# A change to a kernel

A Trainium2 kernel in Tile. Each change is traced through the code before it is run; then its result is given, and at the end why.

## The inputs

From the reference program:

~~~python
D_MODEL = 1024
BATCH = 1
SEQ = 512
DEPTH = 1
DEC_BATCH = 1
DEC_SEQ = 512
PAST_LEN = 128
N_MEM = 256
EPS = 1e-6
S5_WIDTH = D_MODEL // 2
S5_GROUP = 16
S5_GROUPS = S5_WIDTH // S5_GROUP
S5_STATE = 64
DIFF_HEADS = 4
DIFF_DH = D_MODEL // 16
DIFF_VDH = 2 * DIFF_DH
DIFF_QK_WIDTH = 2 * DIFF_HEADS * DIFF_DH
DIFF_WIDTH = DIFF_HEADS * DIFF_VDH
X_HEADS = 4
X_DH = D_MODEL // 8
X_WIDTH = X_HEADS * X_DH
BRANCH_WIDTH = D_MODEL // 2
N_BRANCH = 3
D_FF = -(-8 * D_MODEL // (3 * 256)) * 256
ROPE_THETA = 500000.0
ROPE_DIM = DIFF_DH // 4
Q_BLOCK = 128
IN_SPLITS = (S5_WIDTH,
             S5_WIDTH + DIFF_QK_WIDTH,
             S5_WIDTH + 2 * DIFF_QK_WIDTH,
             S5_WIDTH + 2 * DIFF_QK_WIDTH + DIFF_WIDTH,
             S5_WIDTH + 2 * DIFF_QK_WIDTH + DIFF_WIDTH + X_WIDTH)
IN_COLS = IN_SPLITS[-1] + N_BRANCH * D_MODEL
kernel_name = 'hybrid_s5_diffattn_memory_encoder'
~~~

The reference program's inputs, by name, type and shape:

~~~text
x_prompt: float32 [1, 512, 1024]
x_sample: float32 [1, 512, 1024]
mem_prompt: float32 [1, 256, 1024]
mem_sample: float32 [1, 256, 1024]
norm_mix: float32 [1, 1024]
norm_mem: float32 [1, 1024]
w_in: float32 [1, 1024, 5632]
s5_lambda_re: float32 [1, 2, 32, 64]
s5_lambda_im: float32 [1, 2, 32, 64]
s5_log_step: float32 [1, 2, 32]
s5_b_re: float32 [1, 2, 32, 64, 16]
s5_b_im: float32 [1, 2, 32, 64, 16]
s5_c_re: float32 [1, 2, 32, 16, 64]
s5_c_im: float32 [1, 2, 32, 16, 64]
s5_d: float32 [1, 512]
s5_w_glu: float32 [1, 512, 512]
s5_b_glu: float32 [1, 512]
diff_lambda_q1: float32 [1, 64]
diff_lambda_k1: float32 [1, 64]
diff_lambda_q2: float32 [1, 64]
diff_lambda_k2: float32 [1, 64]
diff_subln: float32 [1, 128]
w_mem_kv: float32 [1, 1024, 1024]
w_up: float32 [1, 3, 512, 1024]
w_out: float32 [1, 1024, 1024]
norm_ffn: float32 [1, 1024]
w_ffn_in: float32 [1, 1024, 5632]
w_ffn_out: float32 [1, 2816, 1024]
norm_final: float32 [1024]
~~~

## The kernel

This version passes the check below. Parts that the changes do not touch are left out, as marked.

~~~python
import math
from contextlib import ExitStack, contextmanager
import numpy as np
import concourse.bass as bass
import concourse.tile as tile
from concourse import mybir
from concourse._compat import with_exitstack
F32 = mybir.dt.float32
F32R = mybir.dt.float32r
I32 = mybir.dt.int32
AF = mybir.ActivationFunctionType
ALU = mybir.AluOpType
AX = mybir.AxisListType
PSUM = bass.MemoryType.PSUM
DRAM = bass.MemoryType.DRAM
P = 128
L = 512
DM = 1024
KD = DM // P
NS = 2
NT = NS * L
EPS = 1e-6
NMEM = 256
FF = 2816
KFF = FF // P
T = 8
NC = L // T
# ... lines 28 to 44 stand in the diff
    wp = ctx.enter_context(tc.tile_pool(name="wp", bufs=2))
    rp = ctx.enter_context(tc.tile_pool(name="rp", bufs=2))
    V.memset(rp.tile([P, 184], F32, name="pad_c", bufs=1), 0.0)
    pools = {}
    def open_tags(es, side=None, **tags):
        for tag, n in tags.items():
            pools[tag] = es.enter_context(tc.tile_pool(name=tag, bufs=n, side=side, reuse_waits="tile"))
    def open_banks(**tags):
        bank_es.close()
        for tag, n in tags.items():
            pools[tag] = bank_es.enter_context(tc.tile_pool(name=tag, bufs=n, space=PSUM, reuse_waits="tile"))
    bank_es = ExitStack()
    open_tags(ctx, ld=4)
    xp_es, phase = ExitStack(), ExitStack()
    open_tags(xp_es, side="right", xp=2 * KD)
    drp = ctx.enter_context(tc.tile_pool(name="drp", bufs=1, space=DRAM))
    def slot(tag, shape=(P, NT), dt=F32, name="sl"):
        return pools[tag].tile(list(shape), dt, tag=tag, name=name)
    def bank(tag="mm"):
        return pools[tag].tile([P, 512], F32, tag=tag, name="bk" + tag)
    def aux():
        return bank("tr")
    ident = cst.tile([P, P], F32, name="ident")
    nc.sync.dma_start(ident, a["ident"])
    vec = cst.tile([P, N_VEC], F32, name="vec")
# ... lines 70 to 72 left out
    V.memset(cst.tile([P, 8], F32, name="pad_l"), 0.0)
    epsc = cst.tile([P, 1], F32, name="epsc")
    S.activation(out=epsc, in_=onec[:, 0:1], func=AF.Copy, scale=EPS)
# ... lines 76 to 78 left out
    def split(hi, lo, src, scale=None):
        if scale is None:
            h = S.copy(hi, src)
            l_ = V.tensor_tensor(out=lo, in0=src, in1=hi.bitcast(F32), op=ALU.subtract)
        else:
            h = S.activation(out=hi, in_=src, func=AF.Copy, scale=scale)
            l_ = V.scalar_tensor_tensor(out=lo, in0=src, scalar=scale, in1=hi.bitcast(F32), op0=ALU.mult, op1=ALU.subtract)
        return h, l_
    last_w = last_s = None
    def weight(src, n=DM, tag=None):
        nonlocal last_w, last_s
        wf = wp.tile([P, DM], F32, tag="wf", name="wf")
        last_w = nc.sync.dma_start(wf[:, :n], src)
        wh, wl = (slot(tag, dt=F32R, name=n_) if tag else wp.tile([P, DM], F32R, tag=n_, name=n_) for n_ in ("wh", "wl"))
        last_s = split(wh[:, :n], wl[:, :n], wf[:, :n])
        return wh, wl
    last_mm = None
    def mm3(outs, wh, wl, xs, k, nk):
        nonlocal last_mm
        ws = slice(k * P, (k + 1) * P)
        for s, (xh, xl) in enumerate(xs):
            PE.matmul(outs[s], wh[:, ws], xh, start=(k == 0), stop=False)
            PE.matmul(outs[s], wh[:, ws], xl, start=False, stop=False)
        for s, (xh, xl) in enumerate(xs):
            last_mm = PE.matmul(outs[s], wl[:, ws], xh, start=False, stop=(k == nk - 1))
    def proj(src, hi, lo, nk=KD, seqs=(0, 1)):
        wh, wl = weight(src, nk * P)
        outs = []
        for s in seqs:
            cs = slice(s * L, (s + 1) * L)
            outs.append(bank())
            for k in range(nk):
                mm3(outs[-1:], wh, wl, [(hi[k][:, cs], lo[k][:, cs])], k, nk)
        return outs
    def sum_sq(acc, x_, first, n=L, eng=PO):
        if first:
            S.square(acc[:, :n], x_)
        else:
            sq = rp.tile([P, L], F32, tag="nsq", name="nsq", bufs=2)
            S.square(sq[:, :n], x_)
            eng.tensor_tensor(out=acc[:, :n], in0=acc[:, :n], in1=sq[:, :n], op=ALU.add)
    def new_acc():
        return rp.tile([P, L], F32, tag="acc", name="acc", bufs=2)
    def rstd(acc, n, nt=4):
        ss = aux()
# ... lines 124 to 132 stand in the diff
            PE.transpose(bc[:, t * P : (t + 1) * P], rs[:, t : t + 1].broadcast_to([P, P]), ident)
        return rs, bc
    open_banks(mm=4, tr=4)
    bD = drp.tile([3, 4, P, NT], F32, name="bD")
    gD = drp.tile([24, P, NT], F32, name="gD")
    mD = drp.tile([4, P, 2, L], F32, name="mD")
    yD = drp.tile([512, T, NS, NC], F32, name="yD")
    uD = drp.tile([512, T, NS, NC], F32, name="uD")
    kx = Ctx()
    kx.__dict__.update(tc=tc, nc=nc, a=a, slot=slot, open_tags=open_tags, aux=aux, drp=drp, ident=ident, vcol=vcol, uD=uD, yD=yD)
    s5 = s5_gen(kx)
    next(s5)
    xh = [slot("xp", dt=F32R, name=f"xh{k}") for k in range(KD)]
    xl = [slot("xp", dt=F32R, name=f"xl{k}") for k in range(KD)]
    mh = [slot("mem", [P, 2, L], F32R, f"mh{i}") for i in range(4)]
    ml = [slot("it" if i else "mem", [P, 2, L], F32R, f"ml{i}") for i in range(4)]
    def mem_part(i):
        mt_ = slot("ld", [P, 2, L], name="mt")
        nc.sync.dma_start(mt_, a["memT"][:, 2 * i : 2 * i + 2, :])
        for j in range(2):
            split(mh[i][:, j, :], ml[i][:, j, :], mt_[:, j, :], scale=vcol("norm_mem", 2 * i + j))
    def sums(src, tag="wb", ss=None, ts=range(4)):
        if ss is None:
            ss = rp.tile([P, 4], F32, tag="ss", name="ss", bufs=3)
        for t in ts:
            tk = slot(tag, [P, DM], name="tk")
            nc.sync.dma_start(tk, src[t])
            S.activation(out=tk, in_=tk, func=AF.Square, accum_out=ss[:, t : t + 1])
        return ss
    xt = [slot("su", [P, KD, L], name="xt0"), [slot("wb", [P, 2, L], name="xt1") for _ in range(4)]]
    xt = [[xt[0][:, k] for k in range(KD)], [xt[1][k // 2][:, k % 2] for k in range(KD)], xt[0], xt[1]]
    def x_load(s, ts=range(4)):
        for i in ts:
            nc.sync.dma_start(xt[2][:, 2 * i : 2 * i + 2] if s == 0 else xt[3][i], a["xT"][s, :, 2 * i : 2 * i + 2, :])
    def x_norm(s, bc, ks):
        cs = slice(s * L, (s + 1) * L)
        for k in ks:
            x_ = xt[s][k]
            V.scalar_tensor_tensor(out=x_, in0=x_, scalar=vcol("norm_mix", k), in1=bc, op0=ALU.mult, op1=ALU.mult)
            S.copy(xh[k][:, cs], x_)
            V.tensor_tensor(out=xl[k][:, cs], in0=x_, in1=xh[k].bitcast(F32)[:, cs], op=ALU.subtract)
    mhk = [mh[i // 2][:, i % 2, :] for i in range(KD)]
    mlk = [ml[i // 2][:, i % 2, :] for i in range(KD)]
    mf = None
    def mem_k(h, w):
        nonlocal mf
        o = aux()
        for i in range(KD):
            mm3([o], *w, [(mhk[i], mlk[i])], i, KD)
        if h % 2 == 0:
            mf = slot("ld", [P, 2, L], name="mf")
        S.copy(mf[:, h % 2], o)
        return mf
    ob = []
    def mem_v(c, w):
        wh, wl = w
        if c == 0:
            ob.extend(bank() for _ in range(4))
        for kk in range(2):
            kt = 2 * c + kk
            wsl = slice(kk * L, kk * L + L)
            for i in range(4):
                tk = slice(i * P, (i + 1) * P)
                PE.matmul(ob[i], mhk[kt][:, tk], wh[:, wsl], start=(kt == 0), stop=False)
                PE.matmul(ob[i], mhk[kt][:, tk], wl[:, wsl], start=False, stop=False)
                PE.matmul(ob[i], mlk[kt][:, tk], wh[:, wsl], start=False, stop=(kt == KD - 1))
    def queued():
        return tc.issue_after(last_w.ins)
    @contextmanager
    def yielding(sp):
        with tc.issue_after(sp[0].ins), tc.issue_after(sp[1].ins):
            yield
    mem_part(0)
    mw = [weight(a["w_mk"][0])]
    for i in range(1, 4):
        mem_part(i)
    mw.append(weight(a["w_mk"][1]))
    with queued():
        next(s5)
        ss0 = sums(a["xN"][0], ts=range(3))
    mem_k(0, mw[0])
    mw.append(weight(a["w_mk"][2]))
    with queued():
        sums(a["xN"][0], ss=ss0, ts=(3,))
        x_load(0, range(2))
    mf0 = mem_k(1, mw[1])
    mw.append(weight(a["w_mk"][3]))
    with queued():
        x_load(0, range(2, 4))
        ss1 = sums(a["xN"][1], ts=range(1))
    _, bc = factor(ss0, DM)
# ... lines 224 to 235 left out
    with yielding(last_s):
        x_norm(0, bc, range(6, 8))
        _, bc = factor(ss1, DM)
        x_norm(1, bc, range(2))
    mem_v(0, mw[4])
    mw.append(weight(a["w_mv"][2]))
    with yielding(last_s):
        x_norm(1, bc, range(2, 6))
    s5_from = last_s
    mem_v(1, mw[5])
    mw.append(weight(a["w_mv"][3]))
# ... lines 247 to 249 left out
    with yielding(last_s):
        x_norm(1, bc, range(6, 8))
    mem_v(2, mw[6])
    mem_v(3, mw[7])
    for s in range(NS):
        mf = slot("ld", [P, 2, L], name="mf")
        for j in range(2):
            S.copy(mf[:, j], ob[2 * s + j])
        nc.sync.dma_start(mD[2 + s], mf)
    uw = [weight(a["w_in"][t]) for t in range(2)]
    with tc.issue_after(s5_from[0].ins):
        next(s5)
    def x_of(k, s):
        return xh[k][:, s * L : (s + 1) * L], xl[k][:, s * L : (s + 1) * L]
    for t2 in range(2):
        if t2:
            uw = [weight(a["w_in"][2 + t]) for t in range(2)]
        us = [slot("ld", [P, T, NS, NC], name="ut") for _ in range(2)]
        for s in range(NS):
            for t in range(2):
                o = bank()
                for k in range(KD):
                    mm3([o], *uw[t], [x_of(k, s)], k, KD)
                S.copy(us[t][:, :, s, :], o.rearrange("p (j c) -> p j c", c=NC))
        for t in range(2):
            nc.sync.dma_start(uD[(2 * t2 + t) * P : (2 * t2 + t + 1) * P], us[t])
    todo = iter(range(24))
    def behind():
        return tc.issue_after(last_mm.ins)
    def gates(n):
        for _ in range(n):
            t = next(todo)
            o = proj(a["w_in"][20 + t], xh, xl)
            gt = slot("ld", name="gt")
            for s in range(NS):
                cs = slice(s * L, (s + 1) * L)
                S.activation(out=gt[:, cs], in_=o[s], func=AF.Tanh, scale=0.5)
            nc.sync.dma_start(gD[t], gt)
    next(s5)
    gates(NG[0])
    next(s5)
    gates(NG[1])
    with behind():
        next(s5)
    next(s5, None)
    open_tags(phase, zt=2, zy=4, zs=8)
# ... lines 296 to 298 left out
    for t in range(4):
        ut, yt = slot("zt", [P, T, NS, NC], name="zu"), slot("zy", [P, T, NS, NC], name="zy")
        nc.sync.dma_start(ut, uD[t * P : (t + 1) * P])
        nc.sync.dma_start(yt, yD[t * P : (t + 1) * P])
        V.scalar_tensor_tensor(out=yt, in0=ut, scalar=vcol("s5_d", t), in1=yt, op0=ALU.mult, op1=ALU.add)
        S.square(ut, yt)
        V.tensor_scalar(out=ut, in0=ut, scalar1=0.044715, scalar2=1.0, op0=ALU.mult, op1=ALU.add)
        V.tensor_tensor(out=ut, in0=ut, in1=yt, op=ALU.mult)
        S.activation(out=ut, in_=ut, func=AF.Tanh, scale=math.sqrt(2.0 / math.pi))
        V.scalar_tensor_tensor(out=yt, in0=ut, scalar=1.0, in1=yt, op0=ALU.add, op1=ALU.mult)
        for s in range(NS):
            split(*(z_[t][:, s * L : (s + 1) * L].rearrange("p (j c) -> p j c", j=T) for z_ in (zh, zl)), yt[:, :, s, :], scale=0.5)
        zs.append(yt)
    gates(NG[2])
    with behind():
        mrs = cst.tile([P, 4], F32, name="mrs")
        mbc = cst.tile([P, L], F32, name="mbc")
        rs_, bc = factor(sums(a["memN"], "ld"), DM)
        V.tensor_copy(mrs, rs_)
        S.copy(mbc, bc)
    bh = rp.tile([P, 4], F32, tag="bh", name="bh")
    V.tensor_scalar_mul(bh, vec[:, VEC["s5_b_glu"][0] : VEC["s5_b_glu"][0] + 4], 0.5)
    for t in range(4):
        o = proj(a["w_glu"][t], zh, zl, 4)
        sg = slot("zt", name="sg")
        for s in range(NS):
            S.activation(out=sg[:, s * L : (s + 1) * L], in_=o[s], func=AF.Tanh, scale=0.5, bias=bh[:, t : t + 1])
        for s in range(NS):
            g_ = sg[:, s * L : (s + 1) * L].rearrange("p (j c) -> p j c", j=T)
# ... lines 328 to 341 stand in the diff
    ves, mes = ExitStack(), ExitStack()
    open_tags(ves, v=4)
    open_tags(phase, mkv=8)
    lp = mes.enter_context(tc.tile_pool(name="lam", bufs=1, reuse_waits="tile"))
    lv = lp.tile([P, 4, 64], F32, tag="lv", name="lv", bufs=1)
    nc.sync.dma_start(lv, a["lamv"])
    V.tensor_tensor(out=lv[:, 0:2, :], in0=lv[:, 0:2, :], in1=lv[:, 2:4, :], op=ALU.mult)
    ld = lp.tile([P, 2], F32, tag="ld", name="ld", bufs=1)
    V.tensor_reduce(out=ld, in_=lv[:, 0:2, :], axis=AX.X, op=ALU.add)
    le = exp_small(nc, lp, ld, 2)
    nlam = cst.tile([P, 1], F32, name="nlam")
    V.tensor_scalar(out=nlam, in0=le[:, 1:2], scalar1=1.0, scalar2=-LAMBDA_INIT, op0=ALU.mult, op1=ALU.add)
    V.tensor_tensor(out=nlam, in0=nlam, in1=le[:, 0:1], op=ALU.subtract)
    g04 = cst.tile([P, 1], F32, name="g04")
    V.tensor_scalar_mul(g04, vcol("diff_subln"), 0.5 * (1.0 - LAMBDA_INIT))
    mkh, mkl, mvh, mvl = [], [], [], []
    for i in range(4):
        th, tl = slot("mkv", [P, 2, L], F32R, "mkvh"), slot("mkv", [P, 2, L], F32R, "mkvl")
        mt_ = slot("ld", [P, 2, L], name="mt")
        nc.sync.dma_start(mt_, mD[i])
        if i < 2:
            V.tensor_tensor(out=mt_, in0=mt_, in1=mbc.unsqueeze(1).broadcast_to([P, 2, L]), op=ALU.mult)
            split(th, tl, mt_)
        else:
            for j in range(2):
                split(th[:, j], tl[:, j], mt_[:, j], scale=mrs[:, 2 * i - 4 + j : 2 * i - 3 + j])
        if i < 2:
            mkh += [th[:, 0], th[:, 1]]
            mkl += [tl[:, 0], tl[:, 1]]
        else:
            mvh.append(th)
            mvl.append(tl)
    mes.close()
    open_banks(mm=2, sc=3, tr=2, oo=1)
    open_tags(phase, xT=4)
    xa = phase.enter_context(tc.tile_pool(name="xa", bufs=2, reuse_waits="tile"))
    xcol = phase.enter_context(tc.tile_pool(name="xcol", bufs=2, reuse_waits="tile"))
    res_ = ExitStack()
    rpp = res_.enter_context(tc.tile_pool(name="rope", bufs=1, side="right", reuse_waits="tile"))
    rope = []
    for nm in ("c", "s"):
# ... lines 383 to 433 stand in the diff
                PE.matmul(oo, mvh[s][:, j, hs], pTh[:, j, :], start=(j == 0), stop=False)
                PE.matmul(oo, mvh[s][:, j, hs], pTl[:, j, :], start=False, stop=False)
                PE.matmul(oo, mvl[s][:, j, hs], pTh[:, j, :], start=False, stop=(j == 1))
# ... lines 437 to 459 stand in the diff
                if is_q:
                    S.activation(out=m_[own, cs], in_=t1[own], func=AF.Copy, scale=0.125)
                    V.scalar_tensor_tensor(out=m_[other, cs], in0=t1[own], scalar=0.125, in1=m_[own, cs].bitcast(F32),
                                           op0=ALU.mult, op1=ALU.subtract)
                else:
                    S.copy(m_[own, cs], t1[own])
# ... lines 466 to 513 stand in the diff
        bh_ = [slot(tags[t], [P, NT], F32R, f"yh{t}") for t in range(4)]
        bl_ = [slot(tags[t], [P, NT], F32R, f"yl{t}") for t in range(4)]
        for t in range(4):
            yt = slot("ld", name="yt")
# ... lines 518 to 575 stand in the diff
    open_tags(tes, side="right", th0=2, tl0=2)
    ses = ExitStack()
    open_tags(ses, side="right", x1=4, xr=2, ts=1)
    x1D = drp.tile([KD, P, NT], F32, name="x1D")
    x1 = {}
    accs = [new_acc() for _ in range(NS)]
    def out_tile(m, s, w):
        cs = slice(s * L, (s + 1) * L)
        xr = slot("xr", [P, L], name="xr")
        nc.sync.dma_start(xr, a["xT"][s, :, m, :])
        ps = bank()
        for k in range(KD):
            mm3([ps], w[0], w[1], [(mgh[k][:, cs], mgl[k][:, cs])], k, KD)
        V.tensor_tensor(out=x1[m][:, cs], in0=ps, in1=xr, op=ALU.add)
        nc.sync.dma_start(x1D[m, :, cs], x1[m][:, cs])
        sum_sq(accs[s], x1[m][:, cs], m == 0)
    def operands(i):
        xa_, xb_ = x1[i], x1[i + 4]
        S.activation(out=xa_, in_=xa_, func=AF.Copy, scale=vcol("norm_ffn", i))
        V.tensor_scalar_mul(xb_, xb_, vcol("norm_ffn", i + 4))
        b11, b12, b21, b22 = xa_[:, 0:L], xa_[:, L:NT], xb_[:, 0:L], xb_[:, L:NT]
        t_ = slot("ts", [P, 4, L], name="ts")
        V.tensor_tensor(out=t_[:, 0], in0=b12, in1=b11, op=ALU.subtract)
        PO.tensor_tensor(out=t_[:, 2], in0=b22, in1=b12, op=ALU.subtract)
        V.tensor_tensor(out=t_[:, 1], in0=b22, in1=t_[:, 0], op=ALU.subtract)
        V.tensor_tensor(out=t_[:, 3], in0=b21, in1=t_[:, 1], op=ALU.subtract)
        j = i // 2
        th, tl = slot(f"th{j}", [P, 7, L], F32R, "th"), slot(f"tl{j}", [P, 7, L], F32R, "tl")
        split(th[:, 0], tl[:, 0], b11)
        split(th[:, 1:3].rearrange("p a n -> p (a n)"), tl[:, 1:3].rearrange("p a n -> p (a n)"), xb_)
        split(th[:, 3:5], tl[:, 3:5], t_[:, 0:2])
        split(th[:, 5:7], tl[:, 5:7], t_[:, 2:4])
        return th, tl
    H = 4 * P
    def weights4(i):
        a1, a2 = (wp.tile([P, DM], F32, tag="wf", name="wf") for _ in range(2))
        nc.sync.dma_start(a1, a["w_fg"][i])
        nc.sync.dma_start(a2, a["w_fu"][i])
        res = {}
        def sp(pool, src, sfx, *names):
            n = len(names) * H
            wh, wl = (pool.tile([P, DM], F32R, tag=t_ + sfx, name=t_, bufs=2) for t_ in ("wh", "wl"))
            split(wh[:, :n], wl[:, :n], src)
            for j, nm in enumerate(names):
                res[nm] = (wh[:, j * H : (j + 1) * H], wl[:, j * H : (j + 1) * H])
        sp(wp, a1, "", "A11", "A12")
        sp(wp, a2[:, H:], "", "A22")
        yield res
        s12, s34 = (slot("ws", name="ws") for _ in range(2))
        PO.tensor_tensor(out=s12[:, :H], in0=a2[:, :H], in1=a2[:, H:], op=ALU.add)
        PO.tensor_tensor(out=s12[:, H:], in0=s12[:, :H], in1=a1[:, :H], op=ALU.subtract)
        PO.tensor_tensor(out=s34[:, H:], in0=a1[:, H:], in1=s12[:, H:], op=ALU.subtract)
        PO.tensor_tensor(out=s34[:, :H], in0=a1[:, :H], in1=a2[:, :H], op=ALU.subtract)
        yield
        sp(ap2, s12, "s", "S1", "S2")
        sp(ap2, s34, "s", "S3", "S4")
        yield
    ops = []
    for i in range(3):
        for m in (i, i + 4):
            x1[m] = slot("x1", name=f"x1_{m}")
            w = weight(a["w_out"][m])
            for s in range(NS):
                out_tile(m, s, w)
        if i < 2:
            ops.append(operands(i))
    x1[3], x1[7] = slot("x1", name="x1_3"), slot("x1", name="x1_7")
    ws = [weight(a["w_out"][m]) for m in (3, 7)]
    for s in range(NS):
        for m, w in zip((3, 7), ws):
            out_tile(m, s, w)
    phase.close()
    open_tags(phase, th1=2, tl1=2, ws=2)
    w0 = weights4(0)
    res0 = next(w0)
    next(w0)
    ops.append(operands(2))
    ops.append(operands(3))
    ses.close()
    ap2 = phase.enter_context(tc.tile_pool(name="ffn", bufs=1, reuse_waits="tile"))
    next(w0)
    aD = [drp.tile([P, NT], F32, name=f"aD{i}") for i in range(KFF)]
    def product(ps, w, o, ks=range(4)):
        wh, wl = w
        for k in ks:
            th, tl = ops[k]
            ws_ = slice(k * P, (k + 1) * P)
            PE.matmul(ps, wh[:, ws_], th[:, o], start=(k == 0), stop=False)
            PE.matmul(ps, wh[:, ws_], tl[:, o], start=False, stop=False)
            PE.matmul(ps, wl[:, ws_], th[:, o], start=False, stop=(k == 3))
    SEVEN = (("A11", 0), ("S2", 4), ("A12", 1), ("S3", 5), ("S1", 3), ("A22", 6), ("S4", 2))
    def products(i, w):
        if i == 0:
            ps = [bank() for _ in range(6)]
# ... lines 670 to 674 left out
            last = bank()
            product(last, w["S4"], 2)
            yield last
        elif i == KFF - 1:
            ps = [bank() for _ in range(6)] + [aux()]
# ... lines 680 to 683 left out
        else:
            for nm, o in SEVEN:
                p_ = bank()
                product(p_, w[nm], o)
                yield p_
    for i in range(KFF):
# ... lines 690 to 695 left out
        def summed(tag, p_, other, bufs=1):
# ... lines 697 to 699 left out
        ps = products(i, w)
        p0 = next(ps)
        if i == 0:
            for s in range(NS):
                _, bc = rstd(accs[s], DM)
# ... lines 705 to 716 left out
        for s, gf, up in ((0, gf0, up0), (1, gf1, up1)):
            cs = slice(s * L, (s + 1) * L)
# ... lines 719 to 726 left out
    open_tags(phase, yo=4)
    aes = ExitStack()
    open_tags(aes, side="right", aa=14, ab=14)
    y, y2 = [], []
    def final(acc, c0, n):
        cs = slice(c0, c0 + n)
        _, bc = rstd(acc, DM, n // P)
# ... lines 734 to 739 left out
    for bi, nb in enumerate(FBLK):
# ... lines 741 to 748 left out
        last, kept = bi == len(FBLK) - 1, {}
        for parts in (((0, L),), ((L, L // 2),), ((L + L // 2, L // 2),)) if last else (((0, L), (L, L)),):
            acc = new_acc() if last else None
            for m in range(KD):
# ... lines 753 to 761 left out
                if not last:
                    wh, wl = weight(wsrc, nb * P)
                elif m in kept:
                    wh, wl = kept[m]
# ... lines 766 to 790 left out
def exp_small(nc, pool, x, n):
    V = nc.vector
# ... lines 793 to 795 left out
    V.tensor_scalar(out=xc, in0=x, scalar1=-87.0, scalar2=88.0, op0=ALU.max, op1=ALU.min)
    V.tensor_scalar(out=t, in0=xc, scalar1=1.4426950408889634, scalar2=ROUND + 127.0, op0=ALU.mult, op1=ALU.add)
    V.tensor_scalar(out=k, in0=t, scalar1=-(ROUND + 127.0), scalar2=None, op0=ALU.add)
    V.scalar_tensor_tensor(out=f, in0=k, scalar=-0.693359375, in1=xc, op0=ALU.mult, op1=ALU.add)
    V.scalar_tensor_tensor(out=f, in0=k, scalar=2.12194440e-4, in1=f, op0=ALU.mult, op1=ALU.add)
    cs = [1.0 / math.factorial(i) for i in range(1, 9)]
    V.tensor_scalar_mul(p, f, cs[7])
    for i in range(6, -1, -1):
        V.scalar_tensor_tensor(out=p, in0=p, scalar=cs[i], in1=f, op0=ALU.add, op1=ALU.mult)
    V.tensor_scalar(out=k.bitcast(I32), in0=t.bitcast(I32), scalar1=23, scalar2=None, op0=ALU.logical_shift_left)
    V.scalar_tensor_tensor(out=p, in0=p, scalar=1.0, in1=k, op0=ALU.add, op1=ALU.mult)
    V.tensor_scalar(out=t, in0=x, scalar1=-87.34, scalar2=None, op0=ALU.is_ge)
    V.tensor_tensor(out=p, in0=p, in1=t, op=ALU.mult)
    return p
def s5_gen(k):
    tc, nc, a, slot, aux, drp, ident = k.tc, k.nc, k.a, k.slot, k.aux, k.drp, k.ident
    V, S, PO, PE = nc.vector, nc.scalar, nc.gpsimd, nc.tensor
    st, pre, rt = ExitStack(), ExitStack(), ExitStack()
    k.open_tags(st, su=1)
    sp = st.enter_context(tc.tile_pool(name="s5", bufs=1, reuse_waits="tile"))
    cp = rt.enter_context(tc.tile_pool(name="s5c", bufs=1, side="right", reuse_waits="tile"))
    V.memset(cp.tile([P, 64], F32, name="pad_s"), 0.0)
    k.open_tags(rt, side="right", it=3, wb=6)
    k.open_tags(pre, mem=5)
    pp = pre.enter_context(tc.tile_pool(name="s5p", bufs=1, reuse_waits="tile"))
# ... lines 821 to 832 left out
    def sm(nm, n=G):
# ... lines 834 to 836 left out
    V.tensor_tensor(out=ea, in0=lr, in1=step, op=ALU.mult)
    V.tensor_tensor(out=th, in0=li, in1=step, op=ALU.mult)
    V.tensor_scalar(out=ea, in0=ea, scalar1=-87.0, scalar2=1.0 / 128.0, op0=ALU.max, op1=ALU.mult)
# ... lines 840 to 842 left out
        V.scalar_tensor_tensor(out=E, in0=E, scalar=1.0 / math.factorial(i), in1=ea, op0=ALU.add, op1=ALU.mult)
    for i in range(7):
        V.scalar_tensor_tensor(out=E, in0=E, scalar=2.0, in1=E, op0=ALU.add, op1=ALU.mult)
    n_, hh = sm("n_"), sm("hh")
    V.tensor_scalar(out=n_, in0=th, scalar1=1.0 / (2.0 * math.pi), scalar2=ROUND, op0=ALU.mult, op1=ALU.add)
    V.tensor_scalar(out=n_, in0=n_, scalar1=-ROUND, scalar2=None, op0=ALU.add)
# ... lines 849 to 851 left out
    V.scalar_tensor_tensor(out=hh, in0=n_, scalar=-c1, in1=th, op0=ALU.mult, op1=ALU.add)
    V.scalar_tensor_tensor(out=hh, in0=n_, scalar=-c2, in1=hh, op0=ALU.mult, op1=ALU.add)
    V.scalar_tensor_tensor(out=hh, in0=n_, scalar=-c3, in1=hh, op0=ALU.mult, op1=ALU.add)
    V.tensor_scalar_mul(hh, hh, 0.5)
    h2, sh, ch = sm("h2"), sm("sh"), sm("ch")
    V.tensor_tensor(out=h2, in0=hh, in1=hh, op=ALU.mult)
    sc = [(-1.0) ** i / math.factorial(2 * i + 1) for i in range(8)]
# ... lines 859 to 862 left out
        V.scalar_tensor_tensor(out=sh, in0=sh, scalar=sc[i], in1=h2, op0=ALU.add, op1=ALU.mult)
        V.scalar_tensor_tensor(out=ch, in0=ch, scalar=cc[i], in1=h2, op0=ALU.add, op1=ALU.mult)
    V.scalar_tensor_tensor(out=sh, in0=sh, scalar=1.0, in1=hh, op0=ALU.add, op1=ALU.mult)
    V.tensor_scalar(out=ch, in0=ch, scalar1=1.0, scalar2=None, op0=ALU.add)
    sn, cm = sm("sn"), sm("cm")
    V.scalar_tensor_tensor(out=sn, in0=sh, scalar=2.0, in1=ch, op0=ALU.mult, op1=ALU.mult)
    V.scalar_tensor_tensor(out=cm, in0=sh, scalar=-2.0, in1=sh, op0=ALU.mult, op1=ALU.mult)
# ... lines 870 to 874 left out
    V.tensor_scalar(out=cp1, in0=cm, scalar1=1.0, scalar2=None, op0=ALU.add)
    V.scalar_tensor_tensor(out=pr[:, 1, :], in0=E, scalar=1.0, in1=cp1, op0=ALU.add, op1=ALU.mult)
    V.scalar_tensor_tensor(out=pi[:, 1, :], in0=E, scalar=1.0, in1=sn, op0=ALU.add, op1=ALU.mult)
    def cmul(eng, outr, outi, ar, ai, br, bi, t1, t2):
        eng.tensor_tensor(out=t1, in0=ar, in1=br, op=ALU.mult)
        eng.tensor_tensor(out=t2, in0=ai, in1=bi, op=ALU.mult)
        eng.tensor_tensor(out=outr, in0=t1, in1=t2, op=ALU.subtract)
        eng.tensor_tensor(out=t1, in0=ar, in1=bi, op=ALU.mult)
        eng.tensor_tensor(out=t2, in0=ai, in1=br, op=ALU.mult)
        eng.tensor_tensor(out=outi, in0=t1, in1=t2, op=ALU.add)
# ... lines 885 to 893 left out
    V.tensor_tensor(out=mr, in0=E, in1=cp1, op=ALU.mult)
    V.tensor_tensor(out=mr, in0=mr, in1=cm, op=ALU.add)
    V.tensor_tensor(out=dn, in0=lr, in1=lr, op=ALU.mult)
    V.tensor_tensor(out=gi, in0=li, in1=li, op=ALU.mult)
    V.tensor_tensor(out=dn, in0=dn, in1=gi, op=ALU.add)
    V.reciprocal(dn, dn)
    cmul(V, gi, gr, pi[:, 1, :], mr, lr, li, ta[:, :G], tb[:, :G])
    V.tensor_tensor(out=gr, in0=gr, in1=dn, op=ALU.mult)
    V.tensor_tensor(out=gi, in0=gi, in1=dn, op=ALU.mult)
# ... lines 903 to 909 left out
    for (q_, x_, s_) in ((qr, xr_, pr), (qi, xi_, pi)):
# ... lines 911 to 926 left out
    def cprod(tag, ar, ai, xr, xi, sub):
        tiles = [slot(tag, [P, 8, 8 if sub else 9, 16], name=n_) for n_ in ("cxr", "cxi")]
        for o_, x1, x2, op in ((tiles[0], ar, ai, ALU.subtract if sub else ALU.add), (tiles[1], ai, ar, ALU.add if sub else ALU.subtract)):
            o_ = o_[:, :, 0:8, :]
            t1 = slot(tag, sh4, name="ct1")
# ... lines 932 to 935 left out
    def input_weights(o):
        res = []
        for w_ in cprod("it", by_group(b_r, o), by_group(b_i, o), by_token(qr, o), by_token(qi, o), True):
            w_ = w_.rearrange("p g e h -> p (g e h)")
            t_ = slot("wb", [P, 8 * P], name="wb")
            for g4 in range(2):
                tr = aux()
# ... lines 943 to 949 left out
    gD = drp.tile([G, 16, 15, 16], F32, name="gD5")
# ... lines 951 to 988 left out
    ss = st.enter_context(tc.tile_pool(name="s5s", bufs=1, reuse_waits="tile"))
    st_t = ss.tile([P, 2, G, NS, NC], F32, name="st")
    PO.memset(st_t[:, :, :, :, 0:1], 0.0)
    for o in range(4):
        for ri, w_ in enumerate(wbs[o]):
            for g4 in range(2):
                ps = aux()
# ... lines 996 to 1009 left out
    for i in range(2, NC):
        p_ = sp.tile([P, 2, G * NS], F32, tag="p_", name="p_")
        q_ = sp.tile([P, 2, G * NS], F32, tag="q_", name="q_")
        V.tensor_tensor(out=p_, in0=sv[:, :, :, i - 1], in1=l8rv, op=ALU.mult)
        V.tensor_tensor(out=q_, in0=sv[:, ::-1, :, i - 1], in1=l8iv, op=ALU.mult)
        V.tensor_tensor(out=p_, in0=p_, in1=sv[:, :, :, i], op=ALU.add)
        V.tensor_tensor(out=sv[:, :, :, i], in0=p_, in1=q_, op=ALU.add)
    yield
    rt.close()
    k.open_tags(rt, side="right", x2=2, ow=6, sy=2)
    yv = k.yD.rearrange("(g h) j s c -> j h g (s c)", h=16)
    for o in range(4):
# ... lines 1022 to 1034 left out
        for g4 in range(2):
            ps = aux()
# ... lines 1037 to 1078 left out
    a["w_in"] = _mtiles(w)
# ... lines 1080 to 1084 left out
    a["w_up"] = np.stack([_mtiles(i["w_up"][0, n]) for n in range(3)])
# ... lines 1086 to 1101 left out
    for nm in ("re", "im"):
# ... lines 1103 to 1121 left out
~~~

## The check

Each version is built for the chip and then run in the instruction-level simulator with its race detector on. The run must end, and the outputs must be finite and agree with the reference within bounds. A version can fail by a data race, a semaphore race, a deadlock, NaN or inf, wrong values, a read of memory that it has not written, or a refusal by the build. The simulator fills memory that was never written with NaN and refuses most reads of bytes that still belong to an earlier tile. Tile gives a tile its slot at its first write; tiles of one tag take their slots in the order in which the code first writes them, while other ready work may be reordered; a deadlock over slots is found when the kernel is built.

## Change 1, to the kernel above

~~~diff
--- before.py
+++ after.py
@@ -28,17 +28,24 @@
 G = 32
 FBLK = (3, 5, 7, 7)
 NG = (7, 5, 7)
-NG_X = ((0, 0), (0, 0), (0, 0), (1, 0))
-NG_D = ((0, 0, 1, 1), (0, 0, 0, 0), (0, 0, 1, 1))
-NM = (0, 3, 4)
-VPOS = (6, 8)
 ROUND = 12582912.0
 class Ctx:
     pass
+class InOrder:
+    def __init__(self, tc, eng):
+        self.tc, self.eng, self.on = tc, eng, False
+    def put(self, ins):
+        if self.on:
+            self.tc.keep_in_program_order(ins)
+        return ins
+    def matmul(self, *args, **kw):
+        return self.put(self.eng.matmul(*args, **kw))
+    def transpose(self, *args, **kw):
+        return self.put(self.eng.transpose(*args, **kw))
 @with_exitstack
 def encoder(ctx: ExitStack, tc: tile.TileContext, a, out):
     nc = tc.nc
-    V, S, PO, PE = nc.vector, nc.scalar, nc.gpsimd, nc.tensor
+    V, S, PO, PE = nc.vector, nc.scalar, nc.gpsimd, InOrder(tc, nc.tensor)
     cst = ctx.enter_context(tc.tile_pool(name="cst", bufs=1))
     edge = ctx.enter_context(tc.tile_pool(name="edge", bufs=1, side="right"))
     V.memset(edge.tile([P, 248], F32, name="pad_r"), 0.0)
@@ -124,9 +131,9 @@
         for t in range(nt):
             PE.matmul(ss[:, t : t + 1], acc[:, t * P : (t + 1) * P], onec[:, 0:1], start=(t == 0), stop=(t == nt - 1))
         return factor(ss, n, nt)
-    def factor(ss, n, nt=4):
+    def factor(ss, n, nt=4, bias=epsc):
         rs = rp.tile([P, 4], F32, tag="rs", name="rs", bufs=4)
-        S.activation(out=rs[:, :nt], in_=ss[:, :nt], func=AF.Sqrt, scale=1.0 / n, bias=epsc)
+        S.activation(out=rs[:, :nt], in_=ss[:, :nt], func=AF.Sqrt, scale=1.0 / n, bias=bias)
         V.reciprocal(rs[:, :nt], rs[:, :nt])
         bc = aux()
         for t in range(nt):
@@ -328,14 +335,16 @@
             V.scalar_tensor_tensor(out=g_, in0=g_, scalar=1.0, in1=zs[t][:, :, s, :], op0=ALU.add, op1=ALU.mult)
         nc.sync.dma_start(bD[0, t], sg)
     phase.close()
-    def softmax_parts(pool, col, sc, n, scale, nm):
+    def softmax_parts(pool, col, sc, n, scale, nm, sums=None, bufs=2):
         nb = col.tile([P, 1], F32, tag=nm + "nb", name="nb")
         V.tensor_reduce(out=nb, in_=sc, axis=AX.X, op=ALU.max, negate=True)
         if scale != 1.0:
             V.tensor_scalar_mul(nb, nb, scale)
-        e = pool.tile([P, n], F32, tag=nm + "e", name="e")
-        sm = col.tile([P, 1], F32, tag=nm + "s", name="sm")
+        e = pool.tile([P, n], F32, tag=nm + "e", name="e", bufs=bufs)
+        sm = col.tile([P, 1], F32, tag=nm + "s", name="sm") if sums is None else sums
         S.activation(out=e, in_=sc, func=AF.Exp, bias=nb, scale=scale, accum_out=sm)
+        if sums is not None:
+            return e, sm
         r = col.tile([P, 1], F32, tag=nm + "r", name="r")
         V.reciprocal(r, sm)
         return e, r
@@ -383,51 +392,103 @@
         r_ = rpp.tile([P, L], F32, tag=f"r{nm}", name=f"r{nm}")
         nc.sync.dma_start(r_, a["rope_" + nm])
         rope.append(r_)
-    def v_half(hf):
+    queue = []
+    owed = 0
+    def fill(n):
+        nonlocal owed
+        owed += n
+        while owed > 0 and queue:
+            r = next(queue[0], None)
+            if r is None:
+                queue.pop(0)
+            else:
+                owed -= r
+        if not queue:
+            owed = 0
+    def finish(g):
+        while any(g is g_ for g_ in queue):
+            fill(1)
+    def units(src, hi, lo, use, nk=KD):
+        wh, wl = weight(src, nk * P)
+        for s in range(NS):
+            cs = slice(s * L, (s + 1) * L)
+            o = bank()
+            for k in range(nk):
+                mm3([o], wh, wl, [(hi[k][:, cs], lo[k][:, cs])], k, nk)
+                if k == nk - 1:
+                    use(s, o)
+                if k % 2 == 1:
+                    yield 6
+    def gate_units():
+        t = next(todo)
+        gt = slot("ld", name="gt")
+        def use(s, o):
+            S.activation(out=gt[:, s * L : (s + 1) * L], in_=o, func=AF.Tanh, scale=0.5)
+        yield from units(a["w_in"][20 + t], xh, xl, use)
+        nc.sync.dma_start(gD[t], gt)
+    def v_units(hf, res):
         ws = [weight(a["w_v"][hf, c]) for c in range(2)]
-        res = []
         for s in range(NS):
-            ob = [bank(), bank()]
-            for kt in range(KD):
-                wh, wl = ws[kt // 4]
-                wsl = slice(kt % 4 * 256, kt % 4 * 256 + 256)
-                for i in range(4):
-                    dst = ob[i // 2][:, (i % 2) * 256 : (i % 2) * 256 + 256]
-                    tk = slice(s * L + i * P, s * L + (i + 1) * P)
-                    PE.matmul(dst, xh[kt][:, tk], wh[:, wsl], start=(kt == 0 and i % 2 == 0), stop=False)
-                    PE.matmul(dst, xh[kt][:, tk], wl[:, wsl], start=False, stop=False)
-                    PE.matmul(dst, xl[kt][:, tk], wh[:, wsl], start=False, stop=(kt == KD - 1 and i % 2 == 1))
             vh, vl = (slot("v2" if hf == 1 and s == 0 else "v", [P, 4, 256], F32R, n_) for n_ in ("vh", "vl"))
-            for t in range(4):
-                split(vh[:, t, :], vl[:, t, :], ob[t // 2][:, (t % 2) * 256 : (t % 2) * 256 + 256])
+            for i2 in range(2):
+                ob = bank()
+                for kt in range(KD):
+                    wh, wl = ws[kt // 4]
+                    wsl = slice(kt % 4 * 256, kt % 4 * 256 + 256)
+                    for i in range(2):
+                        dst = ob[:, i * 256 : i * 256 + 256]
+                        tk = slice(s * L + (2 * i2 + i) * P, s * L + (2 * i2 + i + 1) * P)
+                        PE.matmul(dst, xh[kt][:, tk], wh[:, wsl], start=(kt == 0 and i == 0), stop=False)
+                        PE.matmul(dst, xh[kt][:, tk], wl[:, wsl], start=False, stop=False)
+                        PE.matmul(dst, xl[kt][:, tk], wh[:, wsl], start=False, stop=(kt == KD - 1 and i == 1))
+                    if kt == KD - 1:
+                        split(*(v_[:, 2 * i2 : 2 * i2 + 2, :].rearrange("p t n -> p (t n)") for v_ in (vh, vl)), ob)
+                    if kt % 2 == 1:
+                        yield 6
             res.append((vh, vl))
-        return res
-    for h in range(4):
-        o = proj(a["w_in"][16 + h], xh, xl)
-        qs = []
-        for s in range(NS):
-            qh, ql = (xa.tile([P, L], F32R, tag=n_, name=n_, bufs=3) for n_ in ("qh", "ql"))
-            split(qh, ql, o[s])
-            qs.append((qh, ql))
-        for s in range(NS):
-            if 2 * h + s == VPOS[0]:
-                vv = v_half(0)
+    qs = {}
+    def xq_units(h):
+        def use(s, o):
+            qs[h, s] = tuple(xa.tile([P, L], F32R, tag=n_, name=n_, bufs=3) for n_ in ("qh", "ql"))
+            split(*qs[h, s], o)
+        return units(a["w_in"][16 + h], xh, xl, use)
+    v0, v1, dq0 = [], [], {}
+    for _ in xq_units(0):
+        pass
+    xq = {h: xq_units(h) for h in range(1, 4)}
+    queue += [xq[1], gate_units(), xq[2], xq[3], v_units(0, v0), units(a["w_in"][4], xh, xl, dq0.__setitem__)]
+    PE.on = True
+    steps = [(h, s, lt) for h in range(4) for s in range(NS) for lt in range(4)]
+    es, pT = {}, {}
+    AHEAD = 2
+    for i in range(-AHEAD, len(steps) + 1):
+        if i + AHEAD < len(steps):
+            h, s, lt = steps[i + AHEAD]
+            if h and s == lt == 0:
+                finish(xq[h])
             ms = slice(s * NMEM, (s + 1) * NMEM)
-            pTh = slot("xT", [P, 2, L], F32R, "xpTh")
-            pTl = slot("xT", [P, 2, L], F32R, "xpTl")
-            for lt in range(4):
-                qh, ql = (q_[:, lt * P : (lt + 1) * P] for q_ in qs[s])
-                sc = bank("sc")
-                PE.matmul(sc[:, :NMEM], qh, mkh[h][:, ms], start=True, stop=False)
-                PE.matmul(sc[:, :NMEM], qh, mkl[h][:, ms], start=False, stop=False)
-                PE.matmul(sc[:, :NMEM], ql, mkh[h][:, ms], start=False, stop=True)
-                e, r = softmax_parts(xa, xcol, sc[:, :NMEM], NMEM, P ** -0.5, "x")
-                V.tensor_scalar_mul(e, e, r)
-                tr = aux()
-                for j in range(2):
-                    PE.transpose(tr[:, j * P : (j + 1) * P], e[:, j * P : (j + 1) * P], ident)
-                split(pTh[:, :, lt * P : (lt + 1) * P], pTl[:, :, lt * P : (lt + 1) * P],
-                      tr[:, : 2 * P].rearrange("p (j q) -> p j q", j=2))
+            qh, ql = (q_[:, lt * P : (lt + 1) * P] for q_ in qs[h, s])
+            sc = bank("sc")
+            PE.matmul(sc[:, :NMEM], qh, mkh[h][:, ms], start=True, stop=False)
+            PE.matmul(sc[:, :NMEM], qh, mkl[h][:, ms], start=False, stop=False)
+            PE.matmul(sc[:, :NMEM], ql, mkh[h][:, ms], start=False, stop=True)
+            e, r = softmax_parts(xa, xcol, sc[:, :NMEM], NMEM, P ** -0.5, "x", bufs=3)
+            V.tensor_scalar_mul(e, e, r)
+            es[i + AHEAD] = e
+        fill(5)
+        if 0 <= i < len(steps):
+            h, s, lt = steps[i]
+            if lt == 0:
+                pT[h, s] = tuple(slot("xT", [P, 2, L], F32R, n_) for n_ in ("xpTh", "xpTl"))
+            e = es.pop(i)
+            tr = aux()
+            for j in range(2):
+                PE.transpose(tr[:, j * P : (j + 1) * P], e[:, j * P : (j + 1) * P], ident)
+            split(*(p_[:, :, lt * P : (lt + 1) * P] for p_ in pT[h, s]), tr[:, : 2 * P].rearrange("p (j q) -> p j q", j=2))
+        fill(5)
+        if i > 0 and steps[i - 1][2] == 3:
+            h, s, _ = steps[i - 1]
+            pTh, pTl = pT.pop((h, s))
             oo = bank("oo")
             hs = slice(h * P, (h + 1) * P)
             for j in range(2):
@@ -437,23 +498,23 @@
             osb = xa.tile([P, L], F32, tag="osb", name="xosb", bufs=1)
             S.copy(osb, oo)
             nc.sync.dma_start(bD[2, h, :, s * L : (s + 1) * L], osb)
-            gates(NG_X[h][s])
+    while queue:
+        fill(6)
     phase.close()
-    open_tags(phase, v2=2, qk=8, pT=4)
+    open_tags(phase, v2=2, qk=12, pT=4)
     ap_ = phase.enter_context(tc.tile_pool(name="att", bufs=2, reuse_waits="tile"))
     acol = phase.enter_context(tc.tile_pool(name="acol", bufs=2, reuse_waits="tile"))
     mask = [(i + 8) if i < 8 else (i - 8 if i < 16 else i) for i in range(32)]
     LO, HI = slice(0, 64), slice(64, P)
-    def qk_tile(mt, is_q):
-        o = proj(a["w_in"][mt], xh, xl)
+    def rotated(is_q):
         m0, m1 = (slot("qk", [P, NT], F32R, n_) for n_ in ("m0", "m1"))
         kl = (None, None) if is_q else tuple(slot("qk", [P, NT], F32R, n_) for n_ in ("l0", "l1"))
-        for s in range(NS):
+        def use(s, o):
             cs = slice(s * L, (s + 1) * L)
             t1 = ap_.tile([P, L], F32, tag="t1", name="t1", bufs=1)
-            V.tensor_tensor(out=t1, in0=o[s], in1=rope[0], op=ALU.mult)
+            V.tensor_tensor(out=t1, in0=o, in1=rope[0], op=ALU.mult)
             t2 = ap_.tile([P, L], F32, tag="t2", name="t2", bufs=1)
-            V.stream_shuffle(t2, o[s], mask)
+            V.stream_shuffle(t2, o, mask)
             PO.tensor_tensor(out=t2, in0=t2, in1=rope[1], op=ALU.mult)
             PO.tensor_tensor(out=t1, in0=t1, in1=t2, op=ALU.add)
             for m_, l_, own, other in ((m0, kl[0], LO, HI), (m1, kl[1], HI, LO)):
@@ -466,48 +527,11 @@
                     nc.sync.dma_start(m_[other, cs].bitcast(F32), m_[own, cs].bitcast(F32))
                     V.tensor_tensor(out=l_[own, cs], in0=t1[own], in1=m_[own, cs].bitcast(F32), op=ALU.subtract)
                     nc.sync.dma_start(l_[other, cs].bitcast(F32), l_[own, cs].bitcast(F32))
-        return (m0, m1) if is_q else (m0, m1, *kl)
-    def attend(h, s, q, kk, v):
-        cs = slice(s * L, (s + 1) * L)
-        oo = bank("oo")
-        vs = slice((h % 2) * P, (h % 2) * P + P)
-        vh, vl = v
-        for qh in range(2):
-            pH = slot("pT", [P, 4, 2 * P], F32R, "pH")
-            pL = slot("pT", [P, 4, 2 * P], F32R, "pL")
-            for q2 in range(2):
-                q0 = s * L + (2 * qh + q2) * P
-                er = []
-                for mp in range(2):
-                    sc = bank("sc")
-                    PE.matmul(sc, q[mp][:, q0 : q0 + P], kk[mp][:, cs], start=True, stop=False)
-                    PE.matmul(sc, q[mp][:, q0 : q0 + P], kk[2 + mp][:, cs], start=False, stop=True)
-                    er.append(softmax_parts(ap_, acol, sc, L, 1.0, f"d{mp}"))
-                (e0, r0), (e1, r1) = er
-                V.tensor_tensor(out=r1, in0=r1, in1=nlam, op=ALU.mult)
-                V.tensor_scalar_mul(e0, e0, r0)
-                V.scalar_tensor_tensor(out=e0, in0=e1, scalar=r1, in1=e0, op0=ALU.mult, op1=ALU.add)
-                tr = aux()
-                for j in range(4):
-                    PE.transpose(tr[:, j * P : (j + 1) * P], e0[:, j * P : (j + 1) * P], ident)
-                split(pH[:, :, q2 * P : (q2 + 1) * P], pL[:, :, q2 * P : (q2 + 1) * P], tr.rearrange("p (j q) -> p j q", j=4))
-            od = oo[:, qh * 2 * P : (qh + 1) * 2 * P]
-            for j in range(4):
-                PE.matmul(od, vh[:, j, vs], pH[:, j, :], start=(j == 0), stop=False)
-                PE.matmul(od, vh[:, j, vs], pL[:, j, :], start=False, stop=False)
-                PE.matmul(od, vl[:, j, vs], pH[:, j, :], start=False, stop=(j == 3))
-        osb = rp.tile([P, L], F32, tag="nsq", name="osb", bufs=2)
-        S.copy(osb, oo)
-        tr = aux()
-        ss = rp.tile([P, 4], F32, tag="ss", name="ss", bufs=3)
-        for t in range(4):
-            PE.transpose(tr[:, t * P : (t + 1) * P], osb[:, t * P : (t + 1) * P], ident)
-        sq = new_acc()
-        for t in range(4):
-            S.activation(out=sq[:, t * P : (t + 1) * P], in_=tr[:, t * P : (t + 1) * P], func=AF.Square, accum_out=ss[:, t : t + 1])
-        _, bc = factor(ss, P)
-        V.scalar_tensor_tensor(out=osb, in0=osb, scalar=g04, in1=bc, op0=ALU.mult, op1=ALU.mult)
-        nc.sync.dma_start(bD[1, h, :, cs], osb)
+        return ((m0, m1) if is_q else (m0, m1, *kl)), use
+    qk = {}
+    def qk_units(h, is_q):
+        qk[h, is_q], use = rotated(is_q)
+        yield from units(a["w_in"][(4 if is_q else 8) + h], xh, xl, use)
     mg = [None] * KD
     mgh, mgl = [None] * KD, [None] * KD
     def merge_in(n, tags="yyyy"):
@@ -518,58 +542,137 @@
             nc.sync.dma_start(yt, bD[n, t])
             split(bh_[t], bl_[t], yt, scale=(0.125, None, 0.5)[n])
         return bh_, bl_
-    def merge(n, b, ms, first=False, last=False):
-        for m in ms:
-            gt = slot("ld", name="gl")
-            nc.sync.dma_start(gt, gD[n * KD + m])
-            o = proj(a["w_up"][n, m], *b, 4)
-            if first:
-                mg[m] = slot("mg", name=f"mg{m}")
-            for s in range(NS):
-                cs = slice(s * L, (s + 1) * L)
-                dst = mg[m] if first else gt
-                V.scalar_tensor_tensor(out=dst[:, cs], in0=gt[:, cs], scalar=1.0, in1=o[s], op0=ALU.add, op1=ALU.mult)
-            if not first:
-                PO.tensor_tensor(out=mg[m], in0=mg[m], in1=gt, op=ALU.add)
-            if last:
-                mgh[m] = slot("ms", [P, NT], F32R, f"mgh{m}")
-                mgl[m] = slot("ms", [P, NT], F32R, f"mgl{m}")
-                split(mgh[m], mgl[m], mg[m])
+    def merge_units(n, b, m, first=False, last=False):
+        gt = slot("ld", name="gl")
+        nc.sync.dma_start(gt, gD[n * KD + m])
+        if first:
+            mg[m] = slot("mg", name=f"mg{m}")
+        def use(s, o):
+            cs = slice(s * L, (s + 1) * L)
+            dst = mg[m] if first else gt
+            V.scalar_tensor_tensor(out=dst[:, cs], in0=gt[:, cs], scalar=1.0, in1=o, op0=ALU.add, op1=ALU.mult)
+        yield from units(a["w_up"][n, m], *b, use, 4)
+        if not first:
+            PO.tensor_tensor(out=mg[m], in0=mg[m], in1=gt, op=ALU.add)
+        if last:
+            mgh[m] = slot("ms", [P, NT], F32R, f"mgh{m}")
+            mgl[m] = slot("ms", [P, NT], F32R, f"mgl{m}")
+            split(mgh[m], mgl[m], mg[m])
     mes = ExitStack()
-    v1 = None
-    for h in range(4):
-        if h == 2:
-            vv = v1 or v_half(1)
-        q = qk_tile(4 + h, True)
-        if h < 3:
-            gates(NG_D[h][0])
-        kk = qk_tile(8 + h, False)
-        if h == 3:
-            res_.close()
-            xp_es.close()
-            open_tags(mes, side="right", mg=8, y=8)
-            b0 = merge_in(0)
-        for s in range(NS):
-            if 2 * h + s == VPOS[1]:
-                v1 = v_half(1)
-            if h == 3:
-                merge(0, b0, range(NM[s], NM[s + 1]), first=True)
-            else:
-                gates(NG_D[h][1 + s])
-            attend(h, s, q, kk, vv[s])
-        if h < 3:
-            gates(NG_D[h][3])
-        else:
-            merge(0, b0, range(NM[2], KD), first=True)
-    b2 = merge_in(2)
-    merge(2, b2, range(KD))
+    b0 = []
+    def merges():
+        res_.close()
+        xp_es.close()
+        open_tags(mes, side="right", mg=8, y=8)
+        for m in range(KD):
+            if m == 4:
+                b2 = merge_in(2)
+            yield from merge_units(0, b0[0], m, first=True)
+        for m in range(KD):
+            yield from merge_units(2, b2, m)
+    qk[0, True], use = rotated(True)
+    for s in range(NS):
+        use(s, dq0[s])
+    for _ in qk_units(0, False):
+        pass
+    for _ in gate_units():
+        pass
+    dk = {h: qk_units(h, False) for h in range(1, 4)}
+    v1_ = v_units(1, v1)
+    queue += [qk_units(1, True), dk[1], v1_, qk_units(2, True), dk[2], qk_units(3, True), dk[3], gate_units(), gate_units(), merges()]
+    s0, ss, osb = {}, {}, {}
+    def score(i):
+        h, s, qt = steps[i]
+        cs = slice(s * L, (s + 1) * L)
+        if h and s == qt == 0:
+            finish(dk[h])
+        if qt == 0:
+            s0[h, s] = acol.tile([P, 4], F32, tag="s0", name="s0", bufs=3)
+        q, kk, er = qk[h, True], qk[h, False], []
+        q0 = s * L + qt * P
+        for mp in range(2):
+            sc = bank("sc")
+            PE.matmul(sc, q[mp][:, q0 : q0 + P], kk[mp][:, cs], start=True, stop=False)
+            PE.matmul(sc, q[mp][:, q0 : q0 + P], kk[2 + mp][:, cs], start=False, stop=True)
+            er.append(softmax_parts(ap_, acol, sc, L, 1.0, f"d{mp}", None if mp else s0[h, s][:, qt : qt + 1]))
+        (e0, sm0), (e1, r1) = er
+        V.scalar_tensor_tensor(out=r1, in0=r1, scalar=nlam, in1=sm0, op0=ALU.mult, op1=ALU.mult)
+        V.scalar_tensor_tensor(out=e0, in0=e1, scalar=r1, in1=e0, op0=ALU.mult, op1=ALU.add)
+        es[i] = e0
+    def turn(i):
+        h, s, qt = steps[i]
+        if qt % 2 == 0:
+            pT[h, s, qt // 2] = tuple(slot("pT", [P, 4, 2 * P], F32R, n_) for n_ in ("pH", "pL"))
+        e0 = es.pop(i)
+        tr = aux()
+        for j in range(4):
+            PE.transpose(tr[:, j * P : (j + 1) * P], e0[:, j * P : (j + 1) * P], ident)
+        ps = slice(qt % 2 * P, qt % 2 * P + P)
+        split(*(p_[:, :, ps] for p_ in pT[h, s, qt // 2]), tr.rearrange("p (j q) -> p j q", j=4))
+    def outputs(i):
+        h, s, qt = steps[i]
+        if h == 2 and s == qt - 1 == 0:
+            finish(v1_)
+        vh, vl = (v1 if h >= 2 else v0)[s]
+        vs = slice((h % 2) * P, (h % 2) * P + P)
+        pH, pL = pT.pop((h, s, qt // 2))
+        if qt == 1:
+            osb[h, s] = bank("oo")
+        od = osb[h, s][:, qt // 2 * 2 * P : (qt // 2 + 1) * 2 * P]
+        for j in range(4):
+            PE.matmul(od, vh[:, j, vs], pH[:, j, :], start=(j == 0), stop=False)
+            PE.matmul(od, vh[:, j, vs], pL[:, j, :], start=False, stop=False)
+            PE.matmul(od, vl[:, j, vs], pH[:, j, :], start=False, stop=(j == 3))
+        if qt == 3:
+            o_ = rp.tile([P, L], F32, tag="nsq", name="osb", bufs=2)
+            S.copy(o_, osb[h, s])
+            osb[h, s] = o_
+    def squares(i):
+        h, s, _ = steps[i]
+        tr = aux()
+        ss[h, s] = rp.tile([P, 4], F32, tag="ss", name="ss", bufs=3)
+        for t in range(4):
+            PE.transpose(tr[:, t * P : (t + 1) * P], osb[h, s][:, t * P : (t + 1) * P], ident)
+        sq = new_acc()
+        for t in range(4):
+            S.activation(out=sq[:, t * P : (t + 1) * P], in_=tr[:, t * P : (t + 1) * P], func=AF.Square,
+                         accum_out=ss[h, s][:, t : t + 1])
+        V.scalar_tensor_tensor(out=s0[h, s], in0=s0[h, s], scalar=EPS * P, in1=s0[h, s], op0=ALU.mult, op1=ALU.mult)
+        V.tensor_tensor(out=ss[h, s], in0=ss[h, s], in1=s0[h, s], op=ALU.add)
+    def normed(i):
+        h, s, _ = steps[i]
+        _, bc = factor(ss[h, s], P, bias=0.0)
+        V.scalar_tensor_tensor(out=osb[h, s], in0=osb[h, s], scalar=g04, in1=bc, op0=ALU.mult, op1=ALU.mult)
+        nc.sync.dma_start(bD[1, h, :, s * L : (s + 1) * L], osb[h, s])
+    n = len(steps)
+    for i in range(-1, n + 3):
+        if i + 1 < n:
+            score(i + 1)
+        if i == 22:
+            b0.append(merge_in(0, ["qk", "qk", "qk", "v"]))
+        if i > 2 and steps[i - 3][2] == 3:
+            normed(i - 3)
+        fill(10)
+        if 0 <= i < n:
+            turn(i)
+        if 0 < i <= n and steps[i - 1][2] % 2:
+            outputs(i - 1)
+        fill(10)
+        if 1 < i <= n + 1 and steps[i - 2][2] == 3:
+            squares(i - 2)
+    while queue:
+        fill(6)
+    PE.on = False
     phase.close()
     ves.close()
     open_banks(mm=6, tr=2)
     open_tags(phase, ms=16)
     ves = ExitStack()
     open_tags(ves, z=6)
-    merge(1, merge_in(1, "zzzy"), range(KD), last=True)
+    b1 = merge_in(1, "zzzy")
+    for m in range(KD):
+        for _ in merge_units(1, b1, m, last=True):
+            pass
     mes.close()
     ves.close()
     tes = ExitStack()
~~~

### Trace

**Step 1. The hunks, in order.**
- Constants: `NG_X`, `NG_D`, `NM`, `VPOS` go and `NG = (7, 5, 7)` stays. `InOrder` wraps the TensorE handle and, while `on`, calls `tc.keep_in_program_order(ins)`.
- `factor` gains `bias=epsc`.
- `softmax_parts` gains `sums` and `bufs`.
- Cross attention: `v_half` and the projections of heads 1 to 3 become generators in `queue`, drained by `fill`. The tags include `ld`, `mm` (2 banks), `sc` (3), `tr` (2), `oo` (1), `qh`/`ql` (3), `xT` (4) and `v` (4).
- Differential attention: `qk` goes from 8 to 12 slots. `attend` becomes `score`, `turn`, `outputs`, `squares` and `normed`. `merge` becomes `merge_units`, partly run from the queue.
- The last merge (n=1) drains `merge_units` directly after `PE.on = False`.

**Step 2. New names and operands.** `epsc` is created before `def factor`, so the default binds. PE is used in `encoder` only through `matmul` and `transpose` on the printed lines, and both are wrapped; `s5_gen` takes `nc.tensor` itself. `bias=0.0` is an immediate, and the Trainium skill allows an immediate bias on an ACTIVATE.

**Step 3. Is the delayed normalisation equal?** The old value was e0·r0 + e1·r1·nlam. The new one is e0 + e1·(r1·nlam·sm0), which is the old value times sm0, per query row. The later norm divides by sqrt((ss + EPS·P·s0²)/P), and ss carries sm0² as well. The factor cancels. `s0[h, s][:, qt]` and `ss[:, t]` are both indexed by query block, with queries on partitions. This holds.

**Step 4. Cross phase, `qh` with 3 slots.** The cost per projection is 2 sequences × 4 yields × 6 = 48, and each iteration pays 10 starting at i=-2.
- `xq[1]` s=1 splits at a consumed count of 42, at i=2. It needs qs[0,0], whose last score is step 3, traced at i=1.
- `xq[2]` s=0 splits at 114, in i=9, and needs step 7, traced at i=5.
- `xq[3]` s=1 splits at 186, in the second fill of i=16, and needs the slot of qs[2,0], last read by score step 19 at i=17.

Does the last one lock an ordered PE? The consumed count then stands at 192 and owed is negative, so no further `mm` user comes before score 19. That score uses tag `sc`. The wait ends there.

**Step 5. Hand-over of `dq0`.** The last queue member leaves two `mm` banks held for h=0. `use(s, dq0[s])` reads both before `qk_units(0, False)` asks for a bank. This is in order.

**Step 6. `qk` slots.** q0 2, k0 4, q1 2, k1 4 make 12. The queue in this phase is q1 (to 48), k1 (96), `v1_` (192), q2 (240), k2 (288), q3 (336), k3 (384), gate (432), gate (480), merges. Each iteration pays 20 from i=-1, so the total after iteration i is 20(i+2).

q2 starts after 192, in i=8, while score 7 was traced at i=6, so the h=0 slots can be free. h=3 takes those of h=1: q3 starts in i=13 with its first split at 306, in i=14. Score 15 is at i=14 before the fills. `merge_in(0)` at i=22 takes six, and score 23 comes just before it at i=22. Merges start when 480 is exceeded, at i=23, after `b0.append`. All of these hold.

**Step 7. `v` slots.** `v_units(0)` calls `slot("v")` for vh and vl of both sequences: 4 tiles in `open_tags(ves, v=4)`, all taken. `v_units(1)` puts s=0 in `v2` (2 slots) and s=1 in `v`. When is the s=1 pair first written, and when does a `v` slot free?

v0[0] is read by `outputs` for h=0 s=0 and h=1 s=0. The last such step is 8+3=11, and `outputs(i - 1)` reaches 11 at i=12. v0[1] is held until step 15, at i=16.

`v1_` runs from 96 to 192. s=0 ends at 144. The s=1 block i2=0 reaches `if kt == KD - 1: split(...)` after three more yields, at a consumed count of 162. The total is 160 at the end of i=6 and 170 after the first fill of i=7, so that split is traced at i=7, five iterations before `outputs(11)`. It cannot get a `v` slot until the PE has executed `outputs(11)`.

**Step 8. Can the PE get to `outputs(11)`?** The split holds `mm` bank A, its source. i2=1 takes bank B; its matmuls run, and its split writes the same vh/vl, so it waits too. Both `mm` banks are now held.

At i=8 the total reaches 200, `v1_` ends at 192, and `qk_units(2, True)` starts: `units` calls `bank()` and issues `mm3`. Its first matmul needs A or B. `PE.on` is True, so each matmul goes through `tc.keep_in_program_order`, and `outputs(11)` at i=12 stands behind it. The circle is:
- q2 matmul waits for an `mm` bank;
- the bank waits for the split of v1[1];
- the split waits for a `v` slot;
- the slot waits for `outputs(11)`;
- `outputs(11)` waits behind the q2 matmul on the PE.

Does a `finish` call delay `v1_`? `finish(dk[1])` at score 8 finds it already finished, and `finish` can only advance the queue. Does ready work help? Other engines may reorder, but the PE link is fixed, taking the method at its name since its body is not printed. Without that order the scheduler could lift `outputs(11)` ahead.

**Step 9. Gates.** Before: 7+5+7 plus 1 from `NG_X` plus 2+0+2 from `NG_D` gives 24, equal to `range(24)`; hidden lines can therefore hold no further draw. After: 19, one in the first queue, one drained by `for _ in gate_units()`, two in the second queue, which is 23. Index 23 is never drawn, so `gD[23]` is never written. `merge_units(2, b2, 7)` loads `gD[n * KD + m]` with 2·8+7=23, and no other printed line writes those bytes. That read would bring NaN at run time.

**Step 10. Remaining places.** `oo` has 1 bank: `outputs` at qt=3 copies it out with S, and the next qt=1 comes two steps later. `s0` has 3 buffers and at most two or three live, since `squares` comes two steps after qt=3. The accumulation groups in a `v_units` bank start only with i==0, so the second half finds clear bits and overwrites, as the Trainium skill describes for groups with disjoint columns.

**Step 11. Weighing.** There are two faults. The slot cycle of steps 7 and 8 is met while the kernel is being built, before any simulation. The missing gate 23 would show only in the run, as a read of unwritten DRAM. The forecast is a deadlock over the `v` slots and `mm` banks under the forced PE order, with the unwritten `gD[23]` behind it if the build gets through.

Verdict before the run: it deadlocks (chance of passing: 3 in 100).

### Result

The version deadlocked.

~~~text
DeadlockException: Deadlock detected!
Tile vh_5592 (needed by I-5685, InstTensorCopy from kernel.py::88) is waiting for a slot of tag 'v' of pool 'v' (bufs=4); all of that tag's slots are held by vh_4328, vh_4534, vl_4329, vl_4535.
Tile bkmm_5795 (needed by I-5796, InstMatmult from kernel.py::42) is waiting for a slot of tag 'mm' of pool 'mm' (bufs=2); all of that tag's slots are held by bkmm_5594, bkmm_5687.
Tile wf_6506 (needed by I-6507, InstDMACopy from kernel.py::98) is waiting for a slot of tag 'wf' (without tag= or offset=, a tile's tag is its name) of pool 'wp' (bufs=2); all of that tag's slots are held by wf_6133, wf_6311.
Tile wh_6135 (needed by I-6137, InstTensorCopy from kernel.py::88) is waiting for a slot of tag 'wh' (without tag= or offset=, a tile's tag is its name) of pool 'wp' (bufs=2); all of that tag's slots are held by wh_5791, wh_5981.
If the tiles on a line above must be live at the same time, raise bufs= for their tag or give some of them another tag.
  line 1221, in kernel: with tile.TileContext(nc, schedule_with_timeline_sim=True) as tc:
~~~

## Trying a fix

Steps 7 and 8 found it: `vh_5592` waits for tag `v`, and `bkmm_5795` for an `mm` bank held by `bkmm_5594` and `bkmm_5687`. `v1_` must end after `outputs(11)`. Step 9's undrawn gate 23 needs one more `gate_units()`.

~~~diff
--- before.py
+++ after.py
@@ -580,5 +580,5 @@
     dk = {h: qk_units(h, False) for h in range(1, 4)}
     v1_ = v_units(1, v1)
-    queue += [qk_units(1, True), dk[1], v1_, qk_units(2, True), dk[2], qk_units(3, True), dk[3], gate_units(), gate_units(), merges()]
+    queue += [qk_units(1, True), dk[1], gate_units(), qk_units(2, True), dk[2], v1_, qk_units(3, True), dk[3], gate_units(), gate_units(), merges()]
     s0, ss, osb = {}, {}, {}
     def score(i):
~~~

`v1_` now runs from 240 to 336, and its s=1 split comes at 306, in i=14, after `outputs(11)` at i=12. q2 splits at 162, after score 7; q3 at 354, after score 15. dk[2] ends at 240, dk[3] at 432, before their `finish` calls. The draws reach 24, and merges start after 528, past `b0.append`. The left risk is a fault the deadlock hid, in the merges or later phases, or in a left-out line. Chance of passing: 85 in 100.

The patched version passed the check.

The run confirms that the patched order builds and passes, though not on a chip. It cures both faults for the check. The gate draw and the move of `v1_` were tested only together, so neither is proven alone. "`v1_` must end after `outputs(11)`" is stricter than needed: `v1_` may end earlier, with its last two splits waiting in the two `mm` banks, if the next kept matmul that needs an `mm` bank comes after `outputs(11)`. More `v` slots are another place to mend, untried for space. The patch gives up the earlier place of `v1_` beside the scores.

## Why change 1 failed

The deciding rule comes from the code and the message: a matmul kept in program order must not wait for a slot that a later kept matmul frees. Before the change, `VPOS[1]` was 8, which `2 * h + s` never reaches, so `v_half(1)` was traced at `h == 2`, after every `attend` of heads 0 and 1, and no TensorE order was forced in the attention phases.

The second rule is that every `gD` tile a merge loads needs a gate drawn for it.

On a chip. The build stops while the instructions are being ordered, so no program exists and nothing reaches a chip.

On a chip. The build stops while the instructions are being ordered, so no program exists and nothing reaches a chip.

The trace in hindsight. The forecast of a deadlock was right. Steps 7 and 8 decided it, and both hold.

Step 8 took `keep_in_program_order` at its name, since its body is not printed. The result fits that reading, though the message does not print the order link.

Step 9's second fault never showed in a run, because the deadlock came first. Its count stands: 19 + 1 + 1 + 2 = 23 draws, while `merge_units(2, b2, 7)` reads `gD[23]`. The queue of the patched version holds three gates, making 24.

To carry over. When matmuls are pinned to program order and a work queue is interleaved with them, compute the iteration at which each queued tile is first written and find the last reader of the slot it takes. If that reader is issued later, check that no pinned matmul ahead of it waits for that write, directly or through a bank that the write holds; step 4's `xq[3]` is such a case, and it is safe. Also count the queued work items against the number consumed.
